# A change to a kernel

A Trainium2 kernel in raw Bass. Each change is traced through the code before it is run; then its result is given, and at the end why.

## The inputs

From the reference program:

~~~python
D_MODEL = 1024
BATCH = 1
SEQ = 1024
DEPTH = 2
DEC_BATCH = 1
DEC_SEQ = 32
PAST_LEN = 128
CHUNK = 64
N_EVEN = (DEPTH + 1) // 2
N_ODD = DEPTH // 2
PLE_DIM = 256
NORM_EPS = 1e-6
NEG_INF = -1e30
CONV_W = 4
A_WIDTH = D_MODEL // 2
A_BLOCKS = 8
A_BLK = A_WIDTH // A_BLOCKS
RG_C = 8.0
B_HEADS = 8
B_KV_HEADS = 2
B_HEAD_DIM = 64
B_GROUPS = B_HEADS // B_KV_HEADS
B_Q = B_HEADS * B_HEAD_DIM
B_KV = B_KV_HEADS * B_HEAD_DIM
WINDOW = 128
WIN_CHUNKS = WINDOW // CHUNK
L0_IN = 2 * A_WIDTH + B_Q + 2 * B_KV
L0_MIX = A_WIDTH + B_Q
C_WIDTH = D_MODEL
C_HEADS = 4
C_HEAD_DIM = C_WIDTH // C_HEADS
C_QK_BLK = 4
L1_IN = 3 * C_WIDTH + 2 * C_HEADS
D_FF = ((8 * D_MODEL + 3 * 256 - 1) // (3 * 256)) * 256
kernel_name = 'hybrid_streaming_rglru_swa_mlstm_step'
~~~

The reference program's inputs, by name, type and shape:

~~~text
x_prompt: float32 [1, 1024, 1024]
x_sample: float32 [1, 32, 1024]
cache_a_conv: float32 [1, 1, 3, 512]
state_a_h: float32 [1, 1, 512]
cache_b_k: float32 [1, 1, 128, 2, 64]
cache_b_v: float32 [1, 1, 128, 2, 64]
cache_c_conv: float32 [1, 1, 3, 1024]
state_c_C: float32 [1, 1, 4, 256, 256]
state_c_n: float32 [1, 1, 4, 256]
state_c_m: float32 [1, 1, 4]
p_prompt: float32 [2, 1, 1024, 256]
p_sample: float32 [2, 1, 32, 256]
norm_mix_g: float32 [2, 1024]
norm_ffn_g: float32 [2, 1024]
final_g: float32 [1024]
ab_w_in: float32 [1, 1024, 1792]
ab_conv_w: float32 [1, 4, 512]
ab_conv_b: float32 [1, 512]
ab_w_r: float32 [1, 8, 64, 64]
ab_b_r: float32 [1, 512]
ab_w_i: float32 [1, 8, 64, 64]
ab_b_i: float32 [1, 512]
ab_lambda: float32 [1, 512]
ab_sinks: float32 [1, 8]
ab_w_out: float32 [1, 1024, 1024]
c_w_in: float32 [1, 1024, 3080]
c_b_gate: float32 [1, 8]
c_conv_w: float32 [1, 4, 1024]
c_conv_b: float32 [1, 1024]
c_w_q: float32 [1, 256, 4, 4]
c_w_k: float32 [1, 256, 4, 4]
c_norm_g: float32 [1, 1024]
c_w_out: float32 [1, 1024, 1024]
ffn_w_in: float32 [2, 1024, 5632]
ffn_w_out: float32 [2, 2816, 1024]
ple_w_proj: float32 [2, 256, 1024]
ple_w_gate: float32 [2, 1024, 1024]
~~~

## The kernel

This version passes the check below. Parts that the changes do not touch are left out, as marked.

~~~python
from contextlib import ExitStack, contextmanager
import numpy as np
import concourse.bass as bass
from concourse import mybir
F32 = mybir.dt.float32
F32R = mybir.dt.float32r
ALU = mybir.AluOpType
ACT = mybir.ActivationFunctionType
AX = mybir.AxisListType
ds = bass.ds
P = 128
D = 1024
KT = D // P
TP, TS = 1024, 32
TOK = TP + TS
NT = 3
TW = TOK // NT
LAST = TP - 2 * TW
# ... lines 19 to 24 left out
HD = 64
SLOTS = 11
NQ = 9
CH = 9
# ... lines 29 to 36 left out
B0_IN = 0
B0_OUT = B0_IN + B_IN0
# ... lines 39 to 48 left out
NW = 4
# ... lines 50 to 57 left out
NVEC = (_at + 7) // 8 * 8
assert B1_VO % NW in (0, 2)
class Steps:
    def __init__(self, eng, sem):
        self.eng, self.sem, self.base, self.n = eng, sem, 0, 0
# ... lines 63 to 78 left out
def build(nc, I, O):
    with ExitStack() as ctx:
# ... lines 81 to 83 left out
        def sem(name):
            return ctx.enter_context(nc.semaphore(name))
        o_wh = NRAW * 1024
        o_wl = o_wh + NW * 1024
        o_xh = o_wl + NW * 1024
# ... lines 89 to 93 left out
        wh = at("wh", o_wh, [P, NW, KT, P], F32R)
        wl = at("wl", o_wl, [P, NW, KT, P], F32R)
        xh_flat = at("xh", o_xh, [P, XP], F32R)
        xl_flat = at("xl", o_xl, [P, XP], F32R)
        xh = xh_flat[:, 0:KT * TOK].rearrange("p (k t) -> p k t", k=KT)
        xl = xl_flat[:, 0:KT * TOK].rearrange("p (k t) -> p k t", k=KT)
# ... lines 100 to 107 left out
        tmpa = at("tmpa", m + 14784, [P, 2, TW])
        tmpb = at("tmpb", m + 15488, [P, 2, TW])
        tmp = at("tmp", m + 14784, [P, 4, TW])
        sqsum = at("sqsum", m + 11504, [P, TOK])
        rt = at("rt", m + 16192, [P, TW])
        rstd = at("rstd", m + 16544, [P, TW])
        vecs = at("vecs", m + 16896, [P, NVEC])
        ones = at("ones", m + 16896 + NVEC, [P, P])
        ident = at("ident", m + 16896 + NVEC + 128, [P, P])
        asmall = at("asmall", m + 16896 + NVEC + 256, [P, 8, AT])
        seeds = at("seeds", m + 16896 + NVEC + 288, [P, 24])
        assert NVEC + 256 + 32 + 24 <= 544
        sqx = at("sqx", m + 4248, [P, 12, TW])
# ... lines 121 to 163 left out
        ps = ctx.enter_context(nc.psum_tensor("ps", [P, 8, 512], F32))
        def bank(b, n=TW):
            return ps[:, b, 0:n]
        xsave = nc.dram_tensor("xsave", [P, KT, TOK], F32, kind="Internal").ap()
        vod = nc.dram_tensor("vod", [CH, P, 2 * D], F32, kind="Internal").ap()
        raw_landed = [sem(f"raw_landed{i}") for i in range(NRAW)]
        raw_free = sem("raw_free")
        hi_made = sem("hi_made")
        zero_ready = sem("zero_ready")
        block_done = sem("block_done")
        acc_done = sem("acc_done")
        acc_free = sem("acc_free")
        init_done = sem("init_done")
        const_in = sem("const_in")
        m0_in = sem("m0_in")
        lam_abs = sem("lam_abs")
        lam_exp = sem("lam_exp")
        sp_ready = sem("sp_ready")
        aconv_sent = sem("aconv_sent")
        kv_sent = sem("kv_sent")
        ah_kept = sem("ah_kept")
        ah_sent = sem("ah_sent")
        cconv_sent = sem("cconv_sent")
        m_kept = sem("m_kept")
        m_sent = sem("m_sent")
        c_sent = sem("c_sent")
# ... lines 190 to 195 stand in the diff
        rt_ready = sem("rt_ready")
        rstd_ready = sem("rstd_ready")
        xt_ready = sem("xt_ready")
        xh_ready = sem("xh_ready")
        xl_ready = sem("xl_ready")
        dve_step = sem("dve_step")
        uc_ready = sem("uc_ready")
        gate_done = sem("gate_done")
        gate_out = sem("gate_out")
        et_ready = sem("et_ready")
        iu_done = sem("iu_done")
        sq4_ready = sem("sq4_ready")
        h_ready = sem("h_ready")
        vtr_done = sem("vtr_done")
        v_ready = sem("v_ready")
        y_ready = sem("y_ready")
        yh_ready = sem("yh_ready")
        yl_ready = sem("yl_ready")
        qk_staged = sem("qk_staged")
        s_done = sem("s_done")
        s_read = sem("s_read")
        nm_ready = sem("nm_ready")
        exp_done = sem("exp_done")
# ... lines 219 to 279 left out
        DONE0, FREE0, OFF = {}, {}, {}
        nd, nf = 0, 6
        for name, nb, units in phases:
            DONE0[name], FREE0[name], OFF[name] = nd, nf, nf % 6
# ... lines 284 to 286 left out
        XLN = {n: KT * NT * j for j, n in enumerate(("mix0", "ffn0", "ple0", "mix1", "ffn1", "ple1"))}
        DA = 24
        def hilo(pe, out, whi, wlo, mhi, mlo, first, last):
            pe.matmul(out, whi, mhi, start=first, stop=False)
            pe.matmul(out, whi, mlo, start=False, stop=False)
            return pe.matmul(out, wlo, mhi, start=False, stop=last)
        @block.sync
        def _(sp):
            with sp.Fori(0, NBLK // NRAW) as i:
                for j in range(NRAW):
                    sp.wait_ge(raw_free, NRAW * i + j + 1)
                    sp.dma_start(raw[:, j, :], I["wstream"][NRAW * i + j]).then_inc(raw_landed[j], 16)
        @block.gpsimd
        def _(pool):
            pool.memset(seeds[:, 0:1], 0.0).then_inc(raw_free, NRAW)
            pool.memset(seeds[:, 1:2], 0.0).then_inc(block_done, NW)
            pool.memset(seeds[:, 2:3], 0.0).then_inc(acc_free, 6)
            pool.memset(seeds[:, 3:4], 0.0).then_inc(down_added, DA)
            pool.memset(seeds[:, 4:5], 0.0).then_inc(silu_done, 2)
            for j, s_ in enumerate((rt_ready, rstd_ready, ss_done, xt_ready, xl_ready, cl_ready, num_read, cup_read,
                                    hb_ready, htr_done, ple_added)):
                pool.memset(seeds[:, 8 + j:9 + j], 0.0).then_inc(s_, 1)
            for j in range(2):
                pool.memset(seeds[:, 20 + j:21 + j], 0.0).then_inc(stage_out[j], 16)
            pool.memset(seeds[:, 6:7], 0.0).then_inc(zero_ready, 1)
            zero = seeds[:, 6:7].to_broadcast([P, KT * P])
            pool.wait_ge(zero_ready, 1)
            with pool.Fori(0, NBLK // NW) as i:
                for j in range(NW):
                    r = j % NRAW
                    pool.wait_ge(raw_landed[r], 16 * (NW // NRAW) * i + 16 * (j // NRAW + 1))
                    pool.wait_ge(block_done, NW * i + j + 1)
                    hi = wh[:, j, :, :].rearrange("p k c -> p (k c)")
                    lo = wl[:, j, :, :].rearrange("p k c -> p (k c)")
                    pool.tensor_tensor(hi, raw[:, r, :], zero, ALU.add).then_inc(hi_made, 1)
                    pool.wait_ge(hi_made, NW * i + j + 1)
                    pool.tensor_tensor(lo, raw[:, r, :], hi.bitcast(F32), ALU.subtract).then_inc(raw_free, 1)
        def split_count(b):
            return b + 1 + NRAW
        def done_count(b):
# ... lines 327 to 341 stand in the diff
                    pe.wait_ge(rt_ready, 1 + 3 * ni + tt // 2)
                    pe.matmul(bank(6 + tt % 2), ones[:, :], sqsum[:, tt * TW:(tt + 1) * TW],
                              start=True, stop=True).then_inc(ss_done, 1)
            def dense(slot, b, free, bank0, xl_at=None):
                pe.wait_ge(raw_free, split_count(b))
                for tt in range(NT):
                    pe.wait_ge(acc_free, free + tt + 1)
                    for k in range(KT):
                        if xl_at is not None:
                            pe.wait_ge(xl_ready, 1 + xl_at + KT * tt + k + 1)
                        mm = hilo(pe, bank(bank0 + tt), wh[:, slot, k, :], wl[:, slot, k, :],
                                  xh[:, k, tt * TW:(tt + 1) * TW], xl[:, k, tt * TW:(tt + 1) * TW],
                                  k == 0, k == KT - 1)
                    mm.then_inc(acc_done if tt < NT - 1 else block_done, 1)
            def dense_loop(phase, b0, nb, xl_at=None):
                with pe.Fori(0, nb // NW) as i:
                    for j in range(NW):
                        dense((b0 + j) % NW, b0 + NW * i + j, FREE0[phase] - 6 + (NW * i + j) * 3,
                              (OFF[phase] + 3 * j) % 6, xl_at if j == 0 else None)
            def lru_gates(t):
                pe.wait_ge(uc_ready, t + 1)
                for u in range(6):
                    w, tt = u // 3, u % 3
                    n = 6 * t + u
                    if n >= 2:
                        pe.wait_ge(gate_out, n - 1)
                    pe.matmul(bank(6 + u % 2, 353), lbd[:, w, t, :], uc[t % 2][:, tt * 353:(tt + 1) * 353],
                              start=True, stop=True).then_inc(gate_done, 1)
            def scores(n, kvh):
# ... lines 371 to 373 left out
                for g in range(4):
                    out = ps[:, 2 * kvh + g // 2, (g % 2) * 256:(g % 2) * 256 + 256]
                    mm = pe.matmul(out, qs[kvh * HD:(kvh + 1) * HD, g, :], ks[kvh * HD:(kvh + 1) * HD, :],
                                   start=True, stop=True)
                mm.then_inc(s_done, 1)
            def transpose_p(n, kvh):
# ... lines 380 to 382 left out
                for g in range(4):
                    for kk in range(2):
                        j = 2 * g + kk
                        mm = pe.transpose(ps[:, 4 + j // 4, (j % 4) * P:(j % 4 + 1) * P],
                                          ss[:, kvh, g, kk * P:(kk + 1) * P], ident[:, :])
                mm.then_inc(pt_done, 1)
            def outputs(n, kvh, vslot):
# ... lines 390 to 392 left out
                for g in range(4):
                    for kk in range(2):
                        mm = pe.matmul(ps[:, 6, (2 * g + kvh) * HD:(2 * g + kvh + 1) * HD],
                                       pts[:, 2 * g + kk, :], vtok[:, vslot + kk, kvh * HD:(kvh + 1) * HD],
                                       start=(kk == 0), stop=(kk == 1))
                mm.then_inc(o_done, 1)
            def transpose_o(n):
                pe.wait_ge(o_read, 2 * n + 2)
                for g in range(4):
                    mm = pe.transpose(ps[:, 7, g * P:(g + 1) * P],
                                      otok[:, g, :, :].rearrange("p a d -> p (a d)"), ident[:, :])
                mm.then_inc(ot_done, 1)
# ... lines 405 to 416 left out
            def ffn(layer, b0):
                xl_at = XLN[f"ffn{layer}"]
                c0 = FCH * layer
                def up(cx, b, slot0, first=False):
                    for f in range(2):
                        pe.wait_ge(raw_free, split_count(b + 2 * f + 1))
                        for tt in range(NT):
# ... lines 424 to 428 left out
                            for w in range(2):
                                slot = (slot0 + 2 * f + w) % NW
                                for k in range(KT):
                                    if first and f == 0 and w == 0:
                                        pe.wait_ge(xl_ready, 1 + xl_at + KT * tt + k + 1)
                                    mm = hilo(pe, bank(2 * tt + w), wh[:, slot, k, :], wl[:, slot, k, :],
                                              xh[:, k, tt * TW:(tt + 1) * TW], xl[:, k, tt * TW:(tt + 1) * TW],
                                              k == 0, k == KT - 1)
                            if tt < 2:
                                mm.then_inc(pair_done, 1)
                            else:
                                mm.then_inc(block_done, 2)
                def down(cx, b, slot0, par, pairs):
                    pe.wait_ge(hl_ready, 6 * (cx + 1))
                    for u in range(24):
                        mo, tt = u // 3, u % 3
                        if u % 12 == 0:
                            pe.wait_ge(raw_free, split_count(b + u // 12))
# ... lines 447 to 449 left out
                        slot = (slot0 + u // 12) % NW
                        for kk in range(2):
                            wk = (mo % 4) * 2 + kk
                            mm = hilo(pe, bank(u % 8), wh[:, slot, wk, :], wl[:, slot, wk, :],
                                      hh[:, par, kk, tt * TW:(tt + 1) * TW], hl[:, par, kk, tt * TW:(tt + 1) * TW],
                                      kk == 0, kk == 1)
                        mm.then_inc(block_done if u % 12 == 11 else down_done, 1)
                up(c0, b0, b0 % NW, True)
                with pe.Fori(0, FCH // 2) as i:
                    for j in range(2):
                        cx = c0 + 2 * i + j
                        b = b0 + 4 + 6 * j + 12 * i
                        slot = (b0 + 4 + 6 * j) % NW
                        up(cx + 1, b, slot)
                        down(cx, b + 4, slot, j, 6 * (cx + 1) + 3)
                cx = c0 + FCH - 1
                down(cx, b0 + B_FFN - 2, (b0 + B_FFN - 2) % NW, (FCH - 1) % 2, 6 * cx + 3)
            def ple(layer, b0):
                pe.wait_ge(pl_ready, 2 * (layer + 1))
                pe.wait_ge(raw_free, split_count(b0 + 1))
                pe.wait_ge(down_added, DA + 24 * FCH * (layer + 1))
                for tt in range(NT):
                    for mo in range(KT):
                        u = KT * tt + mo
                        pe.wait_ge(acc_free, FREE0[f"proj{layer}"] - 6 + u + 1)
                        slot = (b0 + mo // 4) % NW
                        for kk in range(2):
                            wk = (mo % 4) * 2 + kk
                            mm = hilo(pe, bank((u + OFF[f"proj{layer}"]) % 6), wh[:, slot, wk, :], wl[:, slot, wk, :],
                                      ph[:, kk, tt * TW:(tt + 1) * TW], pl[:, kk, tt * TW:(tt + 1) * TW],
                                      kk == 0, kk == 1)
                        if u < 23:
                            mm.then_inc(acc_done, 1)
                        else:
# ... lines 484 to 491 stand in the diff
                if j == 0:
                    pe.wait_ge(acc_free, FREE0["in0"] + 3 * 6)
                if j == 4:
                    pe.wait_ge(v_ready, 1)
                if j == 8:
                    pe.wait_ge(v_ready, 2)
                mm = pe.transpose(ps[0:n, 7, (j % 4) * P:(j % 4 + 1) * P], vt[:, j * P:j * P + n], ident[:, :])
                if j in (3, 7, 8):
                    mm.then_inc(vtr_done, 1)
            pe.wait_ge(v_ready, 3)
            for j in range(8, 14):
                dense((B0_IN + j) % NW, B0_IN + j, FREE0["in0"] - 6 + 3 * j, (OFF["in0"] + 3 * j) % 6)
                if 8 <= j < 12:
                    lru_gates(j - 8)
            pe.wait_ge(acc_free, FREE0["in0"] + 42)
            pe.wait_ge(gate_out, 24)
            scores(0, 0)
            scores(0, 1)
            attend(0, 0)
            with pe.Fori(1, NQ - 3) as i:
                attend(i, i)
            attend(NQ - 3, NQ - 3)
            attend(NQ - 2, NQ - 2)
# ... lines 515 to 519 left out
            dense_loop("out0", B0_OUT, KT)
# ... lines 521 to 524 left out
            dense(B1_GATE % NW, B1_GATE, FREE0["g1"] - 6, OFF["g1"], XLN["mix1"])
            dense_loop("u1", B1_U, KT)
# ... lines 527 to 533 left out
            for h in range(H):
                mm = pe.matmul(ps[:, 6, 256 + CH * h:256 + CH * (h + 1)], sel[:, h, :], rsmall[:, 32:32 + CH],
                               start=True, stop=True)
            mm.then_inc(cols_done, 1)
            for half in range(2):
                with pe.Fori(0, 2) as i:
                    for pr in range(2):
                        slot = (2 * pr + B1_VO) % NW
                        pair = 4 * half + 2 * i + pr
                        b = B1_VO + 2 * pair
                        pe.wait_ge(raw_free, split_count(b + 1))
                        for j in range(CH):
                            u = CH * pr + j
                            pe.wait_ge(acc_free, FREE0["vo1"] - 6 + 9 * pair + j + 1)
                            for k in range(KT):
                                mh = xh_flat[:, k * TOK + j * P:k * TOK + (j + 1) * P]
                                ml = xl_flat[:, k * TOK + j * P:k * TOK + (j + 1) * P]
                                out = ps[:, (u + OFF["vo1"]) % 6, 0:2 * P]
                                mm = hilo(pe, out, mh, ml, wh[:, slot:slot + 2, k, :], wl[:, slot:slot + 2, k, :],
                                          k == 0, k == KT - 1)
                            if j < CH - 1:
                                mm.then_inc(acc_done, 1)
                            else:
                                mm.then_inc(block_done, 2)
            def front(n, ucol):
                pe.wait_ge(num_read, 1 + 4 * n)
                for w, b0 in ((1, 2), (0, 6)):
                    if w == 0 and not (isinstance(n, int) and n == 0):
                        pe.wait_ge(cl_ready, n)
                    for t in range(KT):
                        mm = pe.matmul(ps[:, b0 + t // 4, (t % 4) * P:(t % 4 + 1) * P], cbd[:, w, t, :],
                                       uu[:, t, ds(ucol, P)], start=True, stop=True)
                    mm.then_inc(qk_done, 1)
                pe.wait_ge(cup_read, 1 + 8 * n)
                for h in range(H):
                    mm = pe.matmul(ps[:, 4, h * P:(h + 1) * P], sel[:, h, :], arow[:, ds(n * P, P)],
                                   start=True, stop=True)
                mm.then_inc(ab_done, 1)
                pe.wait_ge(qk_out, 2 * n + 1)
                for t in range(KT):
                    mm = pe.transpose(ps[:, t // 4, (t % 4) * P:(t % 4 + 1) * P], ck[:, t, :], ident[:, :])
                mm.then_inc(ktr_done, 1)
                pe.wait_ge(qk_out, 2 * n + 2)
                for h in range(H):
                    for dk in range(2):
                        mm = pe.matmul(ps[:, 5, h * P:(h + 1) * P], ck[:, 2 * h + dk, :], cq[:, 2 * h + dk, :],
                                       start=(dk == 0), stop=(dk == 1))
                mm.then_inc(st_done, 1)
            def transpose_h(n):
                pe.wait_ge(hb_ready, 1 + 4 * n + 4)
                for t in range(KT):
                    mm = pe.transpose(ps[:, 6 + t // 4, (t % 4) * P:(t % 4 + 1) * P],
                                      hb[:, t // 2, (t % 2) * P:(t % 2 + 1) * P], ident[:, :])
                mm.then_inc(htr_done, 1)
            def chunk(n, last):
                pe.wait_ge(v_in, 16 * (n + 1))
                pe.wait_ge(sw_ready, n + 1)
                for h in range(H):
# ... lines 592 to 594 left out
                    for dk in range(2):
                        pe.matmul(bank(b0 + 1, HC + 1), cq[:, 2 * h + dk, :], cs[:, h, dk, :],
                                  start=(dk == 0), stop=(dk == 1))
                    pe.matmul(bank(b0, HC + 1), sw[:, h, :], vb[:, h, :], start=True, stop=True).then_inc(num_done, 1)
                pe.wait_ge(kw_ready, 4 * n + 4)
                for u in range(8):
# ... lines 601 to 605 left out
                    pe.matmul(bank((0, 1, 4, 5)[u % 4], HC + 1), kw[:, u, :], vb[:, u // 2, :],
                              start=True, stop=True).then_inc(cup_done, 1)
            pe.wait_ge(acc_free, FREE0["vo1"] + 72)
# ... lines 609 to 625 left out
            dense_loop("out1", B1_OUT, KT)
# ... lines 627 to 631 left out
        def _(dve):
            step = Steps(dve, dve_step)
            def rstd_of(ni, tt):
                g = 3 * ni + tt
                dve.wait_ge(rt_ready, 1 + g + 1)
                dve.wait_ge(xt_ready, 1 + KT * g)
                dve.reciprocal(rstd[:, :], rt[:, :]).then_inc(rstd_ready, 1)
            def norm(ni):
                gname = ("g_mix0", "g_ffn0", "g_mix1", "g_ffn1")[ni]
                base_h = XLN[("mix0", "ffn0", "mix1", "ffn1")[ni]]
                def low(tt, k):
                    sl = slice(tt * TW, (tt + 1) * TW)
                    dve.wait_ge(xh_ready, base_h + KT * tt + k + 1)
                    dve.tensor_tensor(xl[:, k, sl], tmp[:, k % 4, :], xh[:, k, sl].bitcast(F32),
                                      ALU.subtract).then_inc(xl_ready, 1)
                rstd_of(ni, 0)
                for tt in range(NT):
                    dve.wait_ge(rstd_ready, 1 + 3 * ni + tt + 1)
                    for k in range(KT):
                        dve.wait_ge(xl_ready, 1 + base_h + max(KT * tt + k - 3, 0))
                        dve.scalar_tensor_tensor(tmp[:, k % 4, :], x[:, k, tt * TW:(tt + 1) * TW], vec(gname, k),
# ... lines 653 to 656 left out
                    if tt < NT - 1:
# ... lines 658 to 661 left out
            def add_squares(ni, n, tt, xs, part):
                step(dve.tensor_tensor(tmpb[:, part, :], xs, xs, ALU.mult))
                dve.wait_ge(sq_added, 25 * (ni - 1) + 1 + 3 * n + tt)
                sl = slice(tt * TW, (tt + 1) * TW)
                dve.tensor_tensor(sqsum[:, sl], tmpb[:, part, :], sqsum[:, sl], ALU.add).then_inc(sq_added, 1)
            def unit_wait(tt, done, b):
                if tt < NT - 1:
                    dve.wait_ge(acc_done, done)
                else:
                    dve.wait_ge(block_done, done_count(b))
            def add_loop(phase, b0, ni):
                clear_sums(ni)
                with step.loop(0, KT // 2, 2 * NT) as i:
                    for j in range(2):
                        for tt in range(NT):
                            n = 2 * i + j
                            unit_wait(tt, DONE0[phase] + 2 * n + tt + 1, b0 + n)
                            xs = x[:, ds(n, 1), tt * TW:(tt + 1) * TW].rearrange("p a t -> p (a t)")
                            dve.tensor_tensor(xs, bank((OFF[phase] + 3 * j + tt) % 6), xs, ALU.add).then_inc(acc_free, 1)
                            dve.wait_ge(acc_free, FREE0[phase] + 3 * n + tt + 1)
                            add_squares(ni, n, tt, xs, tt % 2)
            def ffn(layer):
                c0 = FCH * layer
                def hidden(cx, par):
                    def low(v):
                        f, tt = v // 3, v % 3
                        dve.wait_ge(hh_ready, 6 * cx + v + 1)
                        dve.tensor_tensor(hl[:, par, f, tt * TW:(tt + 1) * TW], tmpb[:, v % 2, :],
                                          hh[:, par, f, tt * TW:(tt + 1) * TW].bitcast(F32),
                                          ALU.subtract).then_inc(hl_ready, 1)
                    for v in range(6):
# ... lines 693 to 695 left out
                        dve.tensor_tensor(tmpb[:, v % 2, :], bank(2 * (v % 3) + 1), tmpa[:, v % 2, :],
# ... lines 697 to 700 left out
                def add(cx, b):
                    for u in range(24):
                        mo, tt = u // 3, u % 3
                        if u % 12 == 11:
                            dve.wait_ge(block_done, done_count(b + u // 12))
# ... lines 706 to 708 left out
                        xs = x[:, mo, tt * TW:(tt + 1) * TW]
                        dve.tensor_tensor(xs, bank(u % 8), xs, ALU.add).then_inc(down_added, 1)
                b0 = (B0_FFN, B1_FFN)[layer]
                dve.wait_ge(xl_ready, 1 + XLN[f"ffn{layer}"] + KT * NT)
# ... lines 713 to 718 left out
            def ple(layer, b0):
                base_h = XLN[f"ple{layer}"]
# ... lines 721 to 724 left out
                for tt in range(NT):
                    for k in range(KT):
                        dve.wait_ge(xh_ready, base_h + KT * tt + k + 1)
                        sl = slice(tt * TW, (tt + 1) * TW)
                        dve.tensor_tensor(xl[:, k, sl], x[:, k, sl], xh[:, k, sl].bitcast(F32),
                                          ALU.subtract).then_inc(xl_ready, 1)
                free = FREE0[f"gate{layer}"]
                dve.wait_ge(acc_free, free)
                ni = 2 + 2 * layer
                clear_sums(ni)
                with step.loop(0, KT // 2, 2 * NT) as i:
                    for j in range(2):
                        for tt in range(NT):
# ... lines 738 to 741 left out
                            sl = slice(tt * TW, (tt + 1) * TW)
                            pv = pp[:, ds(n, 1), sl].rearrange("p a t -> p (a t)")
                            xs = x[:, ds(n, 1), sl].rearrange("p a t -> p (a t)")
                            dve.tensor_tensor(tmpb[:, u % 2, :], tmpa[:, u % 2, :], pv, ALU.mult).then_inc(acc_free, 1)
                            dve.wait_ge(acc_free, free + 3 * n + tt + 1)
# ... lines 747 to 776 left out
            dve.wait_ge(acc_free, FREE0["in0"] + 3 * 8)
# ... lines 778 to 811 left out
            dve.wait_ge(block_done, done_count(B0_OUT - 1))
            dve.wait_ge(acc_free, FREE0["in0"] + 42)
            dve.wait_ge(h_ready, AT)
            def y_low(t):
                dve.wait_ge(yh_ready, t + 1)
                yb = (lr1, lr2)[t % 2]
                dve.tensor_tensor(xl[:, t, :], yb[:, 0:TOK], xh[:, t, :].bitcast(F32),
# ... lines 819 to 863 left out
            def out_low(n, col, width):
                dve.wait_ge(oh_ready, n + 1)
                ov = ps[:, 7, :].rearrange("p (g t) -> p g t", g=4)[:, :, 0:width]
                dve.tensor_tensor(xl[:, 4:8, ds(col, width)], ov, xh[:, 4:8, ds(col, width)].bitcast(F32),
# ... lines 868 to 897 left out
            dve.wait_ge(xl_ready, 1 + XLN["mix1"] + KT * NT)
# ... lines 899 to 901 left out
            for tt in range(NT):
                unit_wait(tt, DONE0["g1"] + tt + 1, B1_GATE)
                sl = slice(tt * TW, (tt + 1) * TW)
                step.mark(dve.tensor_scalar(rows[:, 0, sl], ps[0:4, tt, 0:TW], vecs[0:4, VEC["b_gate"]:VEC["b_gate"] + 1],
                                            None, ALU.add))
                dve.tensor_scalar(rows[:, 1, sl], ps[32:36, tt, 0:TW], vecs[32:36, VEC["b_gate"]:VEC["b_gate"] + 1],
                                  None, ALU.add).then_inc(acc_free, 1)
            step(dve.memset(rows[:, 0, TOK:CH * P], NEG))
            step(dve.memset(rows[:, 1, TOK:CH * P], 0.0))
            dve.wait_ge(acc_free, FREE0["g1"] + 3)
# ... lines 912 to 937 left out
            dve.wait_ge(acc_free, FREE0["u1"] + 24)
# ... lines 939 to 971 left out
            def out_low(n, col, width):
                dve.wait_ge(ch_ready, n + 1)
                for t in range(KT):
                    ins = dve.scalar_tensor_tensor(xl[:, t, ds(col, width)],
                                                   ps[:, 6 + t // 4, (t % 4) * P:(t % 4) * P + width], vec("c_g", t),
                                                   xh[:, t, ds(col, width)].bitcast(F32), ALU.mult, ALU.subtract)
# ... lines 978 to 981 left out
            def update(n, u):
                dve.wait_ge(cup_done, 8 * n + u + 1)
                csv = cs[:, u // 2, u % 2, :]
                dve.scalar_tensor_tensor(csv, csv, decay_col(n, u // 2), bank((0, 1, 4, 5)[u % 4], HC + 1),
# ... lines 986 to 989 left out
            def chunk(n, last, nxt):
                for h in range(H):
                    dve.wait_ge(iq_ready, 4 * n + h + 1)
                    dve.tensor_tensor(iq[:, h, :], bank((6, 2)[h % 2], HC + 1), iq[:, h, :],
# ... lines 994 to 1028 left out
            decays(0)
            weigh(0)
            chunk(0, None, 1)
            with step.loop(1, CH - 2, 3 + 4 + 4 + 1 + 7) as i:
                chunk(i, (i - 1, i * P - P, P), i + 1)
            chunk(CH - 2, (CH - 3, (CH - 3) * P, P), CH - 1)
            dve.wait_ge(c_swap, 16)
            chunk(CH - 1, (CH - 2, (CH - 2) * P, P), None)
            for h in range(H):
                normalise(h)
            out_low(CH - 1, TP, TS)
            dve.wait_ge(x_in, 16 * 3)
            add_loop("out1", B1_OUT, 3)
            norm(3)
            ffn(1)
            ple(1, B1_PLE)
            dve.wait_ge(ple_added, 1 + 48)
            for tt in range(NT):
                rstd_of(4, tt)
                dve.wait_ge(rstd_ready, 1 + 12 + tt + 1)
                sl = slice(tt * TW, (tt + 1) * TW)
                for k in range(KT):
                    dve.scalar_tensor_tensor(ybuf[:, k, sl], x[:, k, sl], vec("g_fin", k),
                                             rstd[:, :], ALU.mult, ALU.mult).then_inc(xt_ready, 1)
# ... lines 1053 to 1062 stand in the diff
                act.wait_ge(ss_done, 1 + g + 1)
                act.wait_ge(rstd_ready, 1 + g)
                act.activation(rt[:, :], bank(6 + tt % 2), ACT.Sqrt, bias=vec("eps"), scale=1.0 / D).then_inc(rt_ready, 1)
            def high(ni, tt, k):
# ... lines 1067 to 1075 stand in the diff
                act.dma_start(dist[:, :, :], I["dist"]).then_inc(m0_in, 16)
                act.dma_start(kt[:, 9 * P:10 * P], I["kc"]).then_inc(m0_in, 16)
                act.dma_start(vtok[:, 9, :], I["vc"]).then_inc(m0_in, 16)
                root(0, 0)
                squares(1)
# ... lines 1081 to 1088 stand in the diff
                root(ni, 0)
                for tt in range(NT):
                    for k in range(KT):
                        high(ni, tt, k)
                        if k == KT // 2 and tt < NT - 1:
                            root(ni, tt + 1)
            def ffn(layer):
                c0 = FCH * layer
                def hidden(cx, b, par, outs):
                    if outs:
                        act.wait_ge(down_added, DA + 24 * (cx - 1))
                    def high(v):
                        f, tt = v // 3, v % 3
                        act.wait_ge(h32_ready, 6 * cx + v + 1)
                        act.activation(hh[:, par, f, tt * TW:(tt + 1) * TW], tmpb[:, v % 2, :],
                                       ACT.Copy).then_inc(hh_ready, 1)
                    for v in range(6):
                        f, tt = v // 3, v % 3
                        if tt < 2:
                            act.wait_ge(pair_done, 4 * cx + 2 * f + tt + 1)
                        else:
                            act.wait_ge(block_done, done_count(b + 2 * f + 1))
                        act.activation(tmpa[:, v % 2, :], bank(2 * tt), ACT.Silu).then_inc(sil_ready, 1)
                        if v >= 1:
# ... lines 1113 to 1115 left out
                act.wait_ge(xl_ready, 1 + XLN[f"ffn{layer}"] + KT * NT)
# ... lines 1117 to 1120 left out
            def ple(layer, b0):
# ... lines 1122 to 1125 left out
                off = OFF[f"proj{layer}"]
                for tt in range(NT):
                    sl = slice(tt * TW, (tt + 1) * TW)
                    for k in range(KT):
                        act.activation(xh[:, k, sl], x[:, k, sl], ACT.Copy).then_inc(xh_ready, 1)
                    for mo in range(KT):
                        u = KT * tt + mo
                        if u < 23:
                            act.wait_ge(acc_done, DONE0[f"proj{layer}"] + u + 1)
                        else:
                            act.wait_ge(block_done, done_count(b0 + 1))
                        act.activation(pp[:, mo, sl], bank((u + off) % 6), ACT.Copy).then_inc(acc_free, 1)
                with act.Fori(0, KT // NW) as i:
                    for j in range(NW):
                        for tt in range(NT):
                            n = NW * i + j
                            u = 3 * j + tt
                            unit_wait(tt, DONE0[f"gate{layer}"] + 2 * n + tt + 1, b0 + 2 + n)
                            act.wait_ge(acc_free, FREE0[f"gate{layer}"] + 3 * n + tt - 1)
                            act.activation(tmpa[:, u % 2, :], bank((OFF[f"gate{layer}"] + u) % 6),
                                           ACT.Sigmoid).then_inc(sg_ready, 1)
            def unit_wait(tt, done, b):
                if tt < NT - 1:
                    act.wait_ge(acc_done, done)
                else:
                    act.wait_ge(block_done, done_count(b))
            def load_x(tt):
# ... lines 1153 to 1168 stand in the diff
                        if tt < NT - 1:
                            act.activation(dst[:, off + tt * TW:off + (tt + 1) * TW], src, ACT.Copy).then_inc(acc_free, 1)
                        else:
                            act.activation(dst[:, off + tt * TW:off + TP], src[:, 0:LAST], ACT.Copy)
                            act.activation(dst[:, sample:sample + TS], src[:, LAST:TW], ACT.Copy).then_inc(acc_free, 1)
                        continue
                    sl = slice(tt * TW, (tt + 1) * TW)
                    if j == 5:
                        act.activation(vt[:, sl], src, ACT.Copy).then_inc(acc_free, 1)
                    elif j < 10:
                        act.activation(qt0[:, j - 6, sl], src, ACT.Copy).then_inc(acc_free, 1)
                    else:
                        act.activation(ga[:, j - 10, sl], src, ACT.Gelu_apprx_tanh).then_inc(acc_free, 1)
            def lru(t):
                act.wait_ge(h_ready, t)
                for u in range(6):
                    act.wait_ge(gate_done, 6 * t + u + 1)
                    dst, b = ((lr1, "b_r"), (lr3, "b_i"))[u // 3]
                    sl = slice((u % 3) * 353, (u % 3 + 1) * 353)
                    act.activation(dst[:, sl], bank(6 + u % 2, 353), ACT.Sigmoid, bias=vec(b, t)).then_inc(gate_out, 1)
                act.wait_ge(gate_out, 6 * t + 6)
                act.activation(lr2[:, :], lr1[:, :], ACT.Exp, scale=asmall[:, 4, t:t + 1]).then_inc(et_ready, 1)
                act.activation(lr1[:, :], lr1[:, :], ACT.Tanh, scale=asmall[:, 5, t:t + 1]).then_inc(et_ready, 1)
                act.wait_ge(et_ready, 2 * t + 2)
                act.wait_ge(iu_done, t + 1)
# ... lines 1194 to 1200 stand in the diff
                    act.dma_start(O["a_conv_o"][:, :, 0:3], ua[:, :, TP:TP + 3]).then_inc(aconv_sent, 16)
                    act.dma_start(O["a_conv_o"][:, :, 3:6], ua[:, :, UA - 3:UA]).then_inc(aconv_sent, 16)
                    act.dma_start(O["k_o"][:, 0:P], kt[:, TP:TP + P]).then_inc(kv_sent, 16)
                    act.dma_start(O["k_o"][:, P:P + TS], kt[:, 10 * P:10 * P + TS]).then_inc(kv_sent, 16)
                if j == 6:
                    act.wait_ge(acc_free, FREE0["in0"] + 18)
                    act.dma_start(O["v_o"], vt[:, TOK - P - TS:TOK]).then_inc(kv_sent, 16)
            for j in range(3):
                act.wait_ge(vtr_done, j + 1)
                if j < 2:
                    act.activation(vtok[:, 4 * j + 1:4 * j + 5, :].rearrange("p a d -> p (a d)"), ps[:, 7, :],
                                   ACT.Copy).then_inc(v_ready, 1)
                else:
                    act.activation(vtok[0:TS, 10, :], ps[0:TS, 7, 0:P], ACT.Copy).then_inc(v_ready, 1)
            act.wait_ge(sp_ready, 2)
            for j in range(8, 14):
                copy_out(j)
                if 8 <= j < 12:
                    lru(j - 8)
            act.wait_ge(h_ready, AT)
            act.activation(asmall[:, 2, :], ua[:, :, TP - 1], ACT.Copy).then_inc(ah_kept, 1)
            act.activation(asmall[:, 3, :], ua[:, :, CA - 1], ACT.Copy).then_inc(ah_kept, 1)
            act.wait_ge(ah_kept, 2)
            act.dma_start(O["a_h_o"], asmall[:, 2:4, :]).then_inc(ah_sent, 16)
            act.wait_ge(block_done, done_count(B0_OUT - 1))
            for t in range(AT):
                act.wait_ge(y_ready, t + 1)
                act.activation(xh[:, t, :], (lr1, lr2)[t % 2][:, 0:TOK], ACT.Copy).then_inc(yh_ready, 1)
            act.wait_ge(yl_ready, AT)
            act.dma_start(x[:, 0:4, :], I["xT"][:, 0:4, :]).then_inc(x_in, 16)
# ... lines 1231 to 1248 left out
            def out_high(n, col, width):
                act.wait_ge(ot_done, n + 1)
                act.activation(xh[:, 4:8, ds(col, width)],
# ... lines 1252 to 1272 left out
            act.dma_start(x[:, 4:8, :], I["xT"][:, 4:8, :]).then_inc(x_in, 16)
# ... lines 1274 to 1277 left out
            act.dma_start(praw[:, :, :], I["pT"][0]).then_inc(p_in, 16)
            act.wait_ge(acc_free, FREE0["out0"] + 24)
# ... lines 1280 to 1284 left out
            act.dma_start(cbd[:, :, :, :], I["cbd"]).then_inc(c_in, 16)
            act.dma_start(sel[:, :, :], I["sel"]).then_inc(c_in, 16)
            act.dma_start(cmask[:, :], I["cmask"]).then_inc(c_in, 16)
            norm(2)
            act.wait_ge(x_saved, 16)
            act.wait_ge(xl_ready, 1 + XLN["mix1"] + KT * NT)
            act.dma_start(uu[:, :, 3 + TP:6 + TP], I["c_conv"]).then_inc(c_in, 16)
            act.wait_ge(c_in, 64)
            act.wait_ge(pads_ready, 2)
            def u_out(n, j):
                for tt in range(NT):
                    unit_wait(tt, DONE0["u1"] + 2 * n + tt + 1, B1_U + n)
                    src = bank((OFF["u1"] + 3 * j + tt) % 6)
                    dst = uu[:, ds(n, 1), :].rearrange("p a t -> p (a t)")
                    if tt < NT - 1:
                        act.activation(dst[:, 3 + tt * TW:3 + (tt + 1) * TW], src, ACT.Copy).then_inc(acc_free, 1)
                    else:
                        act.activation(dst[:, 3 + tt * TW:3 + TP], src[:, 0:LAST], ACT.Copy)
                        act.activation(dst[:, 6 + TP:6 + TOK], src[:, LAST:TW], ACT.Copy).then_inc(acc_free, 1)
# ... lines 1304 to 1314 left out
            with act.Fori(0, KT // NW) as i:
                for j in range(NW):
                    u_out(NW * i + j, j)
            act.wait_ge(acc_free, FREE0["u1"] + 24)
            act.activation(seeds[:, 5:6], seeds[:, 0:1], ACT.Copy).then_inc(block_done, 1)
# ... lines 1320 to 1331 left out
            def vo_out(pair, pr, it, func, j):
                u = CH * pr + j
                if j < CH - 1:
                    act.wait_ge(acc_done, DONE0["vo1"] + 8 * pair + j + 1)
                else:
                    act.wait_ge(block_done, done_count(B1_VO + 2 * pair + 1))
                act.wait_ge(stage_out[u % 2], 16 + 16 * (CH * it + u // 2))
                act.activation(stage[:, u % 2, :], ps[:, (u + OFF["vo1"]) % 6, 0:2 * P], func).then_inc(acc_free, 1)
                act.wait_ge(acc_free, FREE0["vo1"] + CH * pair + j + 1)
# ... lines 1341 to 1373 left out
            def out_high(n, col, width):
                act.wait_ge(htr_done, 1 + n + 1)
                for t in range(KT):
                    ins = act.activation(xh[:, t, ds(col, width)], ps[:, 6 + t // 4, (t % 4) * P:(t % 4) * P + width],
                                         ACT.Copy, scale=vec("c_g", t))
                ins.then_inc(ch_ready, 1)
            def chunk(n, last, nxt):
                act.wait_ge(cup_read, 1 + 8 * n)
                for h in range(H):
                    act.wait_ge(num_done, 4 * n + h + 1)
                    act.activation(iq[:, h, :], bank((7, 3)[h % 2], HC + 1), ACT.Copy,
# ... lines 1385 to 1387 left out
                if nxt is not None:
# ... lines 1389 to 1393 left out
                    act.activation(seeds[:, 7:8], seeds[:, 0:1], ACT.Exp)
                    powers(nxt)
                act.wait_ge(var_ready, 4 * n + 4)
                act.activation(st[:, 40:44], st[:, 25:32:2], ACT.Sqrt, bias=vec("eps")).then_inc(sd_ready, 1)
# ... lines 1398 to 1402 left out
            act.wait_ge(acc_free, FREE0["vo1"] + 72)
# ... lines 1404 to 1412 left out
            act.dma_start(cs[:, :, :, :], I["c0"]).then_inc(c_swap, 16)
# ... lines 1414 to 1421 left out
            act.dma_start(praw[:, :, :], I["pT"][1]).then_inc(p_in, 16)
            act.wait_ge(acc_free, FREE0["out1"] + 24)
# ... lines 1424 to 1427 left out
            for tt in range(NT):
                root(4, tt)
            for tt in range(NT):
                act.wait_ge(xt_ready, 1 + KT * NT * 4 + KT * (tt + 1))
                sl = slice(tt * TW, (tt + 1) * TW)
                act.dma_start(O["yT"][:, :, sl], ybuf[:, :, sl]).then_inc(y_sent, 16)
            act.wait_ge(y_sent, 16 * NT)
            for s_, n_ in ((aconv_sent, 32), (kv_sent, 48), (ah_sent, 16), (cconv_sent, 32), (m_sent, 16)):
                act.wait_ge(s_, n_)
def tiles(v):
# ... lines 1438 to 1453 left out
def kernel(x_prompt, x_sample, cache_a_conv, state_a_h, cache_b_k, cache_b_v, cache_c_conv, state_c_C, state_c_n,
# ... lines 1455 to 1464 left out
    a["xT"] = feature_major(x_prompt, x_sample)
# ... lines 1466 to 1495 left out
    put("g_mix0", tiles(norm_mix_g[0]))
    put("g_ffn0", tiles(norm_ffn_g[0]))
    put("g_mix1", tiles(norm_mix_g[1]))
    put("g_ffn1", tiles(norm_ffn_g[1]))
    put("g_fin", tiles(final_g))
    put("a_w", np.concatenate([tiles(ab_conv_w[0, j]) for j in range(4)], axis=1))
    put("a_b", tiles(ab_conv_b[0]))
    put("b_r", tiles(ab_b_r[0]))
    put("b_i", tiles(ab_b_i[0]))
    put("lam", tiles(ab_lambda[0]))
    put("h0", tiles(state_a_h[0, 0]))
    put("sink", np.broadcast_to(ab_sinks[0], (P, 8)))
    put("c_w", np.concatenate([tiles(c_conv_w[0, j]) for j in range(4)], axis=1))
    put("c_b", tiles(c_conv_b[0]))
    put("c_g", tiles(c_norm_g[0]))
# ... lines 1511 to 1515 left out
    a["ones"] = np.ones((P, P), f)
# ... lines 1517 to 1555 left out
~~~

## The check

Each version is built for the chip and then run in the instruction-level simulator with its race detector on. The run must end, and the outputs must be finite and agree with the reference within bounds. A version can fail by a data race, a semaphore race, a deadlock, NaN or inf, wrong values, a read of memory that it has not written, or a refusal by the build. The simulator fills memory that was never written with NaN and refuses most reads of bytes that still belong to an earlier tile.

## Change 1, to the kernel above

~~~diff
--- before.py
+++ after.py
@@ -190,6 +190,7 @@
         y_sent = sem("y_sent")
         x_in = sem("x_in")
         xt_in = [sem(f"xt_in{i}") for i in range(NT)]
+        x0_in = sem("x0_in")
         sq_ready = sem("sq_ready")
         sq_added = sem("sq_added")
         ss_done = sem("ss_done")
@@ -327,15 +328,33 @@
             return b + 1 + NW
         @block.tensor
         def _(pe):
-            def input_sums():
+            def input_sum(tt, k):
+                if tt == 2 and k == 0:
+                    pe.wait_ge(rt_ready, 2)
+                pe.wait_ge(sq_ready, KT * tt + k + 1)
+                mm = pe.matmul(bank(6 + tt % 2), ones[:, :], sqx[:, (KT * tt + k) % 12, :],
+                               start=(k == 0), stop=(k == KT - 1))
+                if k == KT - 1:
+                    mm.then_inc(ss_done, 1)
+            def first_blocks():
+                for k in range(KT):
+                    input_sum(0, k)
                 for tt in range(NT):
-                    if tt == 2:
-                        pe.wait_ge(rt_ready, 2)
-                    for k in range(KT):
-                        pe.wait_ge(sq_ready, KT * tt + k + 1)
-                        mm = pe.matmul(bank(6 + tt % 2), ones[:, :], sqx[:, (KT * tt + k) % 12, :],
-                                       start=(k == 0), stop=(k == KT - 1))
-                    mm.then_inc(ss_done, 1)
+                    for j in range(4):
+                        u = 4 * tt + j
+                        pe.wait_ge(raw_free, split_count(B0_IN + j))
+                        pe.wait_ge(acc_free, FREE0["in0"] - 6 + u + 1)
+                        for k in range(KT):
+                            if j == 0:
+                                pe.wait_ge(xl_ready, 1 + XLN["mix0"] + KT * tt + k + 1)
+                            slot = (B0_IN + j) % NW
+                            mm = hilo(pe, bank((OFF["in0"] + u) % 6), wh[:, slot, k, :], wl[:, slot, k, :],
+                                      xh[:, k, tt * TW:(tt + 1) * TW], xl[:, k, tt * TW:(tt + 1) * TW],
+                                      k == 0, k == KT - 1)
+                            if j == 0 and tt < NT - 1 and k < 4:
+                                input_sum(tt + 1, 2 * k)
+                                input_sum(tt + 1, 2 * k + 1)
+                        mm.then_inc(acc_done if tt < NT - 1 else block_done, 1)
             def norm(ni):
                 for tt in range(NT):
                     pe.wait_ge(sq_added, 25 * ni - 3 + tt + 1)
@@ -484,8 +503,9 @@
                             mm.then_inc(block_done, 2)
                 dense_loop(f"gate{layer}", b0 + 2, KT, XLN[f"ple{layer}"])
             pe.wait_ge(const_in, 16 * 3)
-            input_sums()
-            dense_loop("in0", B0_IN, 8, XLN["mix0"])
+            first_blocks()
+            for j in range(4, 8):
+                dense((B0_IN + j) % NW, B0_IN + j, FREE0["in0"] - 6 + 3 * j, (OFF["in0"] + 3 * j) % 6)
             pe.wait_ge(m0_in, 16 * 5)
             for j in range(9):
                 n = P if j < 8 else TS
@@ -1053,10 +1073,13 @@
         @block.scalar
         def _(act):
             def squares(tt):
-                act.wait_ge(xt_in[tt], 16)
+                if tt > 0:
+                    act.wait_ge(xt_in[tt], 16)
                 act.wait_ge(ss_done, 1 + tt)
                 sl = slice(tt * TW, (tt + 1) * TW)
                 for k in range(KT):
+                    if tt == 0 and k % 4 == 0:
+                        act.wait_ge((x0_in, xt_in[0])[k // 4], 16)
                     act.activation(sqx[:, (KT * tt + k) % 12, :], x[:, k, sl], ACT.Square).then_inc(sq_ready, 1)
             def root(ni, tt):
                 g = 3 * ni + tt
@@ -1067,9 +1090,10 @@
                 act.wait_ge(xt_ready, 1 + KT * (3 * ni + tt) + k + 1)
                 act.activation(xh[:, k, tt * TW:(tt + 1) * TW], tmp[:, k % 4, :], ACT.Copy).then_inc(xh_ready, 1)
             def input_norm():
-                act.wait_ge(xt_in[0], 16)
+                act.wait_ge(zero_ready, 1)
+                act.activation(seeds[:, 23:24], seeds[:, 6:7], ACT.Sqrt)
+                squares(0)
                 load_x(1)
-                squares(0)
                 load_x(2)
                 act.dma_start(ua[:, :, 3 + TP:6 + TP], I["a_conv"]).then_inc(m0_in, 16)
                 act.dma_start(lbd[:, :, :, :], I["lbd"]).then_inc(m0_in, 16)
@@ -1081,8 +1105,8 @@
                 for tt in range(NT):
                     for k in range(KT):
                         high(0, tt, k)
-                        if k == KT // 2 and tt < NT - 1:
-                            root(0, tt + 1)
+                    if tt < NT - 1:
+                        root(0, tt + 1)
                     if tt == 0:
                         squares(2)
             def norm(ni):
@@ -1153,16 +1177,18 @@
                 sl = slice(tt * TW, (tt + 1) * TW)
                 act.dma_start(x[:, :, sl], I["xT"][:, :, sl]).then_inc(xt_in[tt], 16)
             act.dma_start(vecs[:, :], I["vecs"]).then_inc(const_in, 16)
-            load_x(0)
+            act.dma_start(x[:, 0:4, 0:TW], I["xT"][:, 0:4, 0:TW]).then_inc(x0_in, 16)
+            act.dma_start(x[:, 4:8, 0:TW], I["xT"][:, 4:8, 0:TW]).then_inc(xt_in[0], 16)
             act.dma_start(ones[:, :], I["ones"]).then_inc(const_in, 16)
             act.dma_start(ident[:, :], I["ident"]).then_inc(const_in, 16)
             act.wait_ge(lam_abs, 1)
             act.activation(asmall[:, 0, :], asmall[:, 6, :], ACT.Exp, scale=-1.0).then_inc(lam_exp, 1)
             input_norm()
-            def copy_out(j):
-                for tt in range(NT):
-                    unit_wait(tt, DONE0["in0"] + 2 * j + tt + 1, B0_IN + j)
-                    src = bank((OFF["in0"] + 3 * j + tt) % 6)
+            def copy_out(j, tiles=range(NT)):
+                for tt in tiles:
+                    u, done = (4 * tt + j, 4 * tt + j) if j < 4 else (3 * j + tt, 2 * j + tt)
+                    unit_wait(tt, DONE0["in0"] + done + 1, B0_IN + j)
+                    src = bank((OFF["in0"] + u) % 6)
                     if j < 5:
                         dst, sample = (ua[:, j, :], 6 + TP) if j < 4 else (kt[:, :], 10 * P)
                         off = 3 if j < 4 else P
@@ -1194,7 +1220,10 @@
                 act.activation(uc[t % 2][:, :], lr1[:, :], ACT.Sqrt, scale=4.0).then_inc(sq4_ready, 1)
             act.wait_ge(m0_in, 16 * 5)
             act.wait_ge(init_done, 2 + AT + 4)
-            for j in range(8):
+            for tt in range(NT):
+                for j in range(4):
+                    copy_out(j, (tt,))
+            for j in range(4, 8):
                 copy_out(j)
                 if j == 4:
                     act.wait_ge(acc_free, FREE0["in0"] + 15)
~~~

### Trace

1. The hunks in order.
- New semaphore `x0_in`.
- PE: `input_sums` becomes `input_sum(tt, k)`; `first_blocks` runs input blocks 0..3 tile-major, with the sums for tiles 1 and 2 interleaved (banks 0..5 and 6/7, `acc_free`, `acc_done`, `block_done`, `xl_ready`, `sq_ready`).
- PE main: blocks 4..7 go through `dense`, unrolled.
- ACT `squares`: tile 0 waits per half.
- ACT `input_norm`: a Sqrt into `seeds[:, 23:24]`, and `squares(0)` before `load_x(1)`.
- ACT: `root(0, tt+1)` moves behind all eight `high` calls.
- ACT: the load of x tile 0 is split in two.
- ACT `copy_out`: takes a tile list and a new unit index for j<4.
- ACT: the caller's loop is tile-major for j<4.

2. Split load. Halves k 0..3 and 4..7 increment `x0_in` and `xt_in[0]`, 16 each, one DMA per semaphore. `squares(0)` waits on `(x0_in, xt_in[0])[k // 4]` at k=0 and k=4, before the first read of each half. DVE also reads tile 0 in `norm(0)`. Does it see both halves? `rstd_of` waits `rt_ready` 2, which comes from `root(0,0)` on ACT, behind `squares(0)` on that same queue and behind `ss_done` 2. Both DMA waits precede that increment, so the reads are ordered.

3. Sqrt warm-up. Its source `seeds[:, 6:7]` is written by Pool's memset, which increments `zero_ready`; ACT waits `zero_ready` 1 first. Pool's memsets precede every Pool wait, so this cannot stall. Column 23: the printed writers use 0..4, 6, 8..18 (eleven semaphores), 20, 21, and ACT's 5 and 7. The tile has 24 columns, so 23 is in bounds and unshared. Sqrt of 0 is 0. Legal for ScalarE, SBUF to SBUF.

4. Squares and sums. `sqx` has 12 slots. Tile 0 uses 0..7, tile 1 uses 8..11 and 0..3, tile 2 uses 4..11. `squares(1)` waits `ss_done` 2: seed 1 plus the tile 0 sum. `squares(2)` waits 3, hence after the tile 1 sum, which covers slots 8..11; slots 4..7 were released by tile 0. On PE, `input_sum(2,0)` waits `rt_ready` 2, so root 0 has read bank 6 before it is restarted. Tile 1 uses bank 7. Each sum's start and stop fall at k=0 and k=7; inside the dense loop, k=0..3 issues sums 0..7, all eight. The open dense group lies in banks 0..5, and the Trainium skill's PSUM page says a first-matmul flag clears only the bank it writes, so interleaved groups in different banks do not disturb each other.

5. Is there a cycle through `root(0,1)`? It waits `ss_done` 3. PE completes that at tt=0, j=0, k=3, after `xl_ready` for k=0..3 (values 2..5). ACT reaches the root only after `high(0,0,7)`, which needs `xt_ready` 9. DVE's step k=7 is preceded by `wait_ge(xl_ready, 1 + base_h + max(KT*tt + k - 3, 0))` = 5, so lows 0..3 were already issued and done. PE therefore needs nothing later. DVE's `rstd_of(0,1)` waits `xt_ready` 9, and the `if tt < NT - 1` sits outside the k loop by indentation, so DVE does not wait for the root before emitting the eight products. Its body is left out.

6. Same question for `root(0,2)`, waiting `ss_done` 4. PE reaches the tile 2 sums at tt=1, j=0, unit 4. Before that it runs units 0..3 in banks 0..3, waiting `acc_free` 1..4, and unit 4 waits 5; the seed is 6. Weights 0..3 need `raw_free` up to `split_count(3)`; Pool converts four blocks on the `block_done` seed of 4. The tile 2 squares are issued by ACT after `root(0,1)` and before `high(0,1,*)`, which needs nothing from PE. `xl_ready` 10..13 come from lows of tile 1, issued before DVE's k=7 wait of 13. So the chain advances without `copy_out`, which is the only thing that raises `acc_free` past 6 and starts after `input_norm`. Unit 6 waits 7 until then; ACT's tile 2 `high` calls depend on DVE alone. No cycle closes.

7. `rt`/`rstd` reuse. `root(0,1)` waits `rstd_ready` 2, i.e. reciprocal 0 finished with `rt`. `rstd_of(0,1)` waits for all tile 0 products. Both unchanged and still sufficient after the move.

8. Counters in blocks 0..3. PE unit u=4tt+j waits `acc_free` u+1 and uses bank u%6 (OFF is 0). ACT frees in the order tt outer, j inner: the same u. Unit 6 requires 7, the release of unit 0, same bank. Unit 11 requires 12, the release of unit 5. Block 4 starts at u=12 under `dense`, continuing the numbering.
`acc_done`: tiles 0 and 1 give 4tt+j+1 = 1..8; `copy_out` waits exactly those. Block 4 tile 0 gives 9, and 2*4+0+1 = 9.
`block_done`: at tt=2, j=0..3 give 5..8, matching `done_count(j)` = j+1+4. Is slot 0 released too early? Its tt=0 and tt=1 uses precede on PE, and the skill's TensorE page says matmuls complete in program order, so Pool refilling slot 0 at 5 is safe.

9. Operands in j=1..3. Only j=0 waits `xl_ready`, for all eight k of that tile, earlier on the same queue; blocks 4..7 follow all three tiles. Each xl increment follows DVE's wait on the matching `xh_ready`, so xh is covered too. The increment after the k loop uses `mm` of `hilo`; the `mm` in `input_sum` is another function's local.

10. Readers of partial `acc_free` values: ACT's j=4 DMA waits +15 and its j=6 DMA +18, the bank 7 transposes wait +18, DVE waits +24; all lie past the 12 reordered units. Could `copy_out` now overwrite live `sqx` bytes, if `ua` or others alias it? ACT has already waited `ss_done` 4 in `root(0,2)`, so every sum has read them. DVE's tile 2 products likewise stand behind that root. Bank 7's root read precedes all copies and therefore the transposes.

11. Forecast. No fault emerged. The riskiest point is the later `root(0,1)`, now behind PE's interleaved sums; it is closed by DVE's `xl_ready` wait at k=7, which guarantees the four lows PE needs. The reordered bank rotation agrees on both sides. Remaining doubt rests with left-out lines. The version should run to the end with correct values.

Verdict before the run: it passes the check (chance of passing: 89 in 100).

### Result

The version passed the check. It also gave the right result on a Trainium2 chip.

## Why change 1 passed

A near version failed with a data race:

~~~text
RaceCondition: Single-core race (core 0)
READ(seeds_72) without proper synchronization with prior op WRITE(seeds_72) which is Pool instruction #5, but this READ is only synchronized with Pool instructions through #4.
Prior Instruction I-147 :  PL Memset out=[dt.float32@seeds_72_set:[[24, 128], [1, 1]]] mode=Const constant=0  update:S[raw_free]+=2
Current Instruction I-12347 : ACT Activation out=[dt.float32@seeds_72_set+23:[[24, 128], [1, 1]]] in=[dt.float32@seeds_72_set:[[24, 128], [1, 1]], 0, 1, 0] func=ActivationFunctionType.Sqrt 
~~~

From that version to this one:

~~~diff
--- before.py
+++ after.py
@@ -1091,5 +1091,6 @@
                 act.activation(xh[:, k, tt * TW:(tt + 1) * TW], tmp[:, k % 4, :], ACT.Copy).then_inc(xh_ready, 1)
             def input_norm():
-                act.activation(seeds[:, 23:24], seeds[:, 0:1], ACT.Sqrt)
+                act.wait_ge(zero_ready, 1)
+                act.activation(seeds[:, 23:24], seeds[:, 6:7], ACT.Sqrt)
                 squares(0)
                 load_x(1)
~~~

The place where this version could most easily have broken is the new warm-up at the head of `input_norm`, which makes ACT read `seeds`, a tile that Pool writes. One line keeps it right: `act.wait_ge(zero_ready, 1)`, here with the source `seeds[:, 6:7]`. The memset of that column carries `.then_inc(zero_ready, 1)`, so the increment belongs to the very instruction that writes the bytes ACT reads.

The near version read `seeds[:, 0:1]` with no wait in front. Its message names that pair: the Pool memset of column 0, I-147, which updates `raw_free`, against the ACT Sqrt, I-12347, writing at `seeds_72_set+23`. The message says ACT was synchronised with Pool only through #4, while the memset is #5.

The rule comes from the message and the architecture page: engines run in parallel and only a semaphore orders them.

The reordered dense blocks hold as well. PE and ACT use the same unit number, `4 * tt + j`, for banks and `acc_free`. The moved `root(0, tt + 1)` cannot starve PE, because DVE's k=7 wait gives `xl_ready` 5 at tile 0 and 13 at tile 1, the values PE needs before the last of the interleaved sums.

The trace in hindsight. The forecast was right. Step 3 decided the point on which the near version failed: it paired `seeds[:, 6:7]` with the `zero_ready` increment on its own memset. Steps 5, 6 and 8 closed the deadlock and counter risks; recounted, `xl_ready` 5 at tile 0, 13 at tile 1, `acc_done` 9 for block 4 and `block_done` 5 to 8 all agree with the code. 

Step 5 rested partly on left-out lines after DVE's product and under `if tt < NT - 1`; step 8 took OFF as 0, which `nd, nf = 0, 6` gives if in0 is the first phase, in lines left out. The pass settles both for the simulator, and the chip run gave the right result.

To carry over. When a change adds an ACT instruction that reads a tile Pool initialises, even one whose result is unused, check that ACT is first synchronised with Pool through the memset of those bytes, for example by a wait on the semaphore that this memset increments.
